# A change to a kernel

A Trainium2 kernel in Tile. Each change is traced through the code before it is run; then its result is given, and at the end why.

## The inputs

From the reference program:

~~~python
D_MODEL = 1024
BATCH = 1
SEQ = 512
DEPTH = 1
CHUNK = 64
N_META = 16
Q_BLOCK = 128
HEAD_DIM = 64
ROPE_DIM = HEAD_DIM // 4
ROPE_THETA = 500000.0
SB_HEADS = 8
DSA_HEADS = 8
KV_LATENT = 128
NOPE_DIM = HEAD_DIM - ROPE_DIM
IDX_HEADS = 8
IDX_DIM = 64
TOPK_MAX = 256
N_GROUPS = 4
EXP_PER_GROUP = 8
N_EXPERTS = N_GROUPS * EXP_PER_GROUP
TOP_E = 2
D_EXPERT = 512
EXPERT_BLOCK = 128
NORM_EPS = 1e-6
SB_W = SB_HEADS * HEAD_DIM
DSA_W = DSA_HEADS * HEAD_DIM
SPLITS = (SB_W, SB_W, SB_W, DSA_W, KV_LATENT, ROPE_DIM, IDX_HEADS * IDX_DIM, IDX_DIM, IDX_HEADS, D_MODEL, D_MODEL)
IN_WIDTH = 3 * SB_W + DSA_W + KV_LATENT + ROPE_DIM + IDX_HEADS * IDX_DIM + IDX_DIM + IDX_HEADS + 2 * D_MODEL
kernel_name = "hybrid_sb_dsa_hmoe_meta"
_drawn_inputs = setup_inputs
def setup_inputs(seed: int = 0) -> dict:
    key = jax.random.key(seed)
    ks = jax.random.split(key, 20)
    f32 = jnp.float32
    nrm = lambda k, shape, s: jax.random.normal(k, shape, f32) * s
    return {
        "x": nrm(ks[0], (BATCH, SEQ, D_MODEL), 1.0),
        "meta_tokens": nrm(ks[1], (N_META, D_MODEL), 1.0),
        "norm_mix_g": 1.0 + nrm(ks[2], (DEPTH, D_MODEL), 0.02),
        "w_in": nrm(ks[3], (DEPTH, D_MODEL, IN_WIDTH), D_MODEL ** -0.5),
        "w_uk": nrm(ks[4], (DEPTH, DSA_HEADS, KV_LATENT, NOPE_DIM), KV_LATENT ** -0.5),
        "w_uv": nrm(ks[5], (DEPTH, DSA_HEADS, KV_LATENT, HEAD_DIM), KV_LATENT ** -0.5),
        "w_up_a": nrm(ks[6], (DEPTH, SB_W, D_MODEL), SB_W ** -0.5),
        "w_up_b": nrm(ks[7], (DEPTH, DSA_W, D_MODEL), DSA_W ** -0.5),
        "w_o": nrm(ks[8], (DEPTH, D_MODEL, D_MODEL), D_MODEL ** -0.5),
        "norm_ffn_g": 1.0 + nrm(ks[9], (DEPTH, D_MODEL), 0.02),
        "w_group": nrm(ks[10], (DEPTH, D_MODEL, N_GROUPS), D_MODEL ** -0.5),
        "b_group": nrm(ks[11], (DEPTH, N_GROUPS), 0.01),
        "w_router": nrm(ks[12], (DEPTH, D_MODEL, N_EXPERTS), D_MODEL ** -0.5),
        "b_router": nrm(ks[13], (DEPTH, N_EXPERTS), 0.01),
        "w1": nrm(ks[14], (DEPTH, N_EXPERTS, D_MODEL, D_EXPERT), D_MODEL ** -0.5),
        "w3": nrm(ks[15], (DEPTH, N_EXPERTS, D_MODEL, D_EXPERT), D_MODEL ** -0.5),
        "w2": nrm(ks[16], (DEPTH, N_EXPERTS, D_EXPERT, D_MODEL), D_EXPERT ** -0.5),
        "norm_final_g": 1.0 + nrm(ks[17], (D_MODEL,), 0.02),
    }
def setup_inputs(seed=0):
    import zlib
    import numpy as np
    out = dict(_drawn_inputs(seed))
    spreads = {}
    factors = {'b_group': 3.206, 'b_router': 3.251, 'norm_final_g': 2.873}
    for name, (base, spread) in spreads.items():
        noise = np.random.default_rng([zlib.crc32(name.encode()), seed]).standard_normal(out[name].shape)
        drawn = base * np.exp(spread * noise) if base else spread * noise
        out[name] = __import__('jax').numpy.asarray(drawn.astype(out[name].dtype))
    for name, factor in factors.items():
        out[name] = (out[name] * factor).astype(out[name].dtype)
    return out
~~~

## The kernel

This version passes the check below. Parts that the changes do not touch are left out, as marked.

~~~python
from contextlib import ExitStack
import numpy as np
import concourse.bass as bass
import concourse.tile as tile
from concourse import mybir
from concourse._compat import with_exitstack
F32 = mybir.dt.float32
F32R = mybir.dt.float32r
F16 = mybir.dt.float16
BF16 = mybir.dt.bfloat16
I32 = mybir.dt.int32
U32 = mybir.dt.uint32
AF = mybir.ActivationFunctionType
ALU = mybir.AluOpType
AX = mybir.AxisListType
D = 1024
T = 512
NM = 16
NK = T + NM
NB = 4
NHEAD = 8
HD = 64
NE = 32
DE = 512
EPS = 1e-6
NEG = -1e30
SLOT = 4224
CAP = 64
MAX_OV = 16
O_QA, O_KA, O_VA, O_QB, O_CKV, O_QI, O_KI, O_GA, O_GB = 0, 512, 1024, 1536, 2048, 2192, 2704, 2776, 3800
C_ID, C_I128, C_COS, C_SIN, C_TOK, C_THR, C_TOKB, C_ONCE = 0, 128, 256, 296, 336, 344, 352, 360
C_MASK, C_ROPE, C_N = 360, 488, 616
def constants():
    c = np.zeros((128, C_N), np.float32)
    p = np.arange(128)
    c[:, C_ID:C_ID + 128] = np.eye(128)
    c[:, C_MASK:C_MASK + 128] = np.where(p[None, :] < p[:, None], 0.0, NEG)
    r, m = p[:, None], p[None, :]
    c[:, C_ROPE:C_ROPE + 128] = (r < 64) & (r % 32 < 16) & (m % 64 == r % 32)
    c[:, C_I128:C_I128 + 128] = p[None, :]
    half = 8
    inv = np.power(np.float32(500000.0), -(np.arange(half, dtype=np.float32) / np.float32(half))).astype(np.float32)
    for b in range(5):
        pos = (NM + 128 * b + p if b < 4 else p % 32).astype(np.float32)
        ang = (pos[:, None] * inv[None, :]).astype(np.float32)
        c[:, C_COS + 8 * b:C_COS + 8 * b + 8] = np.cos(ang)
        c[:, C_SIN + 8 * b:C_SIN + 8 * b + 8] = np.sin(ang)
    for b in range(4):
        c[:, C_TOK + b] = 128 * b + p + 1
        c[:, C_TOK + 4 + b] = T + 128 * b + p + 1
        c[:, C_TOKB + b] = p + 1
        c[:, C_TOKB + 4 + b] = 128 * b - 4096
    c[:, C_THR:C_THR + 7] = 64 * np.arange(1, 8)
    return c
def halves(n):
    return [(0, n)] if n <= 512 else [(0, n // 2), (n // 2, n)]
GATES_A = [4, 4, 4, 4]
TOPK = [(3,), (2,), (1, 0), ()]
FAR = NE - 2
LEAD = 5
class Body:
    def __init__(self, ctx, tc, aps):
        self.tc, self.nc = tc, tc.nc
        self.a = aps
        ent = ctx.enter_context
        self.cp = ent(tc.tile_pool(name="cp", bufs=1))
        self.big = ent(tc.tile_pool(name="big", bufs=1))
        self.sm = ent(tc.tile_pool(name="sm", bufs=2))
        self.ps = ent(tc.tile_pool(name="ps", bufs=1, space=bass.MemoryType.PSUM))
        self.dr = ent(tc.tile_pool(name="dr", bufs=1, space=bass.MemoryType.DRAM))
        self.n = 0
        self.loads = []
        self.issued = []
        self.taken = 0
        self.how = []
        self.pre = []
        self.la = 0
        self.ahead = 4
        self.low = None
        self.lows = 0
    def nm(self, s):
        self.n += 1
        return f"{s}{self.n}"
    def R(self, shape, dt=F32, s="r"):
        return self.big.tile(shape, dt, name=self.nm(s), tag="R", bufs=self.NR)
    def W(self, shape, dt=F32R, s="w"):
        return self.big.tile(shape, dt, name=self.nm(s), tag="W", bufs=self.NW)
    def P(self, shape, dt=F32, s="p"):
        return self.big.tile(shape, dt, name=self.nm(s), tag="P", bufs=self.NP)
    def A(self, shape, dt=F32, s="a"):
        return self.big.tile(shape, dt, name=self.nm(s), tag="A", bufs=self.NA)
    def H(self, shape, dt=F32, s="h"):
        return self.big.tile(shape, dt, name=self.nm(s), tag="H", bufs=self.NH)
    NR, NW, NP, NA, NH = 24, 11, 5, 4, 8
    def mm(self):
        return self.ps.tile([128, 512], F32, name=self.nm("mm"), tag="mm", bufs=5)
    def tr(self):
        return self.ps.tile([128, 512], F32, name=self.nm("tr"), tag="tr", bufs=2)
    def av(self):
        return self.ps.tile([128, 512], F32, name=self.nm("av"), tag="av", bufs=1)
    def S(self, shape, dt=F32, s="s", bufs=2, tag=None):
        return self.sm.tile(shape, dt, name=self.nm(s), tag=tag or s, bufs=bufs)
    def C(self, shape, dt=F32, s="c"):
        return self.cp.tile(shape, dt, name=self.nm(s), tag=self.nm(s), bufs=1)
    def queue(self, shape, *pieces, how=None, tile=None):
        self.loads.append((shape, pieces, tile or self.R))
        self.how.append(how or {})
    def run_ahead(self, n=None):
        want = min(len(self.loads), self.taken + (self.ahead if n is None else n))
        while len(self.issued) < want:
            shape, pieces, tile = self.loads[len(self.issued)]
            t = tile(shape, F32, "raw")
            for dst, src in pieces:
                self.nc.sync.dma_start(dst(t), src)
            self.issued.append(t)
    def take(self):
        self.run_ahead(max(self.ahead, 1))
        t = self.issued[self.taken]
        self.issued[self.taken] = None
        self.taken += 1
        self.run_ahead()
        return t
    def one(self):
        return self.pull(1)[0]
    def pull(self, k):
        while len(self.pre) < k + self.la and self.taken < len(self.loads):
            how = self.how[self.taken]
            raw = self.take()
            self.pre.append(raw if how == "raw" else self.split(raw, **how))
        r, self.pre = self.pre[:k], self.pre[k:]
        return r
    def lead(self, k=1):
        for _ in range(k):
            while self.taken < len(self.loads) and self.how[self.taken] == "raw":
                self.pre.append([self.take()])
            hi = None
            if self.taken < len(self.loads):
                raw = self.take()
                hi = self.W([128] + list(raw.shape[1:]))
                self.nc.scalar.activation(hi, raw, AF.Copy)
            self.lower()
            if hi is not None:
                self.low = raw, [hi]
                self.pre.append(self.low[1])
    def lower(self):
        if self.low:
            raw, parts = self.low
            self.lows += 1
            lo = (self.P if self.lows > 16 and self.lows % 6 == 0 else self.W)([128] + list(raw.shape[1:]), F32R, "lo")
            self.nc.vector.tensor_tensor(lo, raw, parts[0].bitcast(F32), ALU.subtract)
            parts.append(lo)
            self.low = None
    def next(self):
        if not self.pre:
            self.lead()
        parts = self.pre.pop(0)
        if self.low and self.low[1] is parts:
            self.lower()
        return parts
    def split(self, raw, n=None, eng=None):
        nc = self.nc
        hi, lo = [self.W([128] + list(raw.shape[1:])) for _ in range(2)]
        r, h, l = (raw, hi, lo) if n is None else [t[:, :, :n] for t in (raw, hi, lo)]
        nc.scalar.activation(h, r, AF.Copy)
        (eng or nc.vector).tensor_tensor(l, r, h.bitcast(F32), ALU.subtract)
        return hi, lo
    def pair_split(self, hi, lo, src, scale=None):
        if scale is None:
            self.nc.scalar.activation(hi, src, AF.Copy)
            return self.nc.vector.tensor_tensor(lo, src, hi.bitcast(F32), ALU.subtract)
        else:
            self.nc.scalar.activation(hi, src, AF.Copy, scale=scale)
            self.nc.vector.scalar_tensor_tensor(lo, src, scale, hi.bitcast(F32), op0=ALU.mult, op1=ALU.subtract)
    def setup(self):
# ... lines 175 to 192 left out
        self.gat = [self.dr.tile([128, 8, 512], F32, name=f"gate{i}", tag=f"gate{i}") for i in range(2)]
        self.u2d = self.dr.tile([T, D], F32, name="u2d", tag="u2d")
        self.y2d = self.dr.tile([2 * T, D], F32, name="y2d", tag="y2d")
        win = a["w_in"].rearrange("(c p) n -> p c n", p=128)
        def unit(*cols, eng=None):
            for kh in range(2):
                pc, at = [], 0
                for c0, n in cols:
                    pc.append((lambda t, at=at, n=n: t[:, :, at:at + n],
                               win[:, 4 * kh:4 * kh + 4, c0:c0 + n]))
                    at += n
                self.queue([128, 4, 256], *pc, how=dict(n=at) if at < 256 else dict(eng=eng))
        def unit128(c0):
            self.queue([128, 8, 128], (lambda t: t, win[:, :, c0:c0 + 128]), how=dict(eng=nc.gpsimd) if c0 >= O_GA else None)
# ... lines 207 to 215 left out
        def gates(k):
            nonlocal n
            for i in range(n, n + k):
                unit128((O_GA if i < 8 else O_GB) + 128 * (i % 8))
            n += k
        def ups(w):
            v = a[w].rearrange("(c p) n -> p c n", p=128)
            for nh in range(2):
                for kp in range(2):
                    self.queue([128, 2, 512], (lambda t: t, v[:, 2 * kp:2 * kp + 2, 512 * nh:512 * nh + 512]))
                yield
# ... lines 227 to 247 left out
        order = []
        for e in range(NE):
            last = iter(pcs[e - 1][8:] if e > 0 else [])
            for g, (piece, c) in enumerate(zip(pcs[e][:8], self.spread(e))):
                order.append(piece)
                order += [next(last) for _ in range(c)]
        order += pcs[NE - 1][8:]
        for i, (shape, src, how) in enumerate(order):
            self.queue(shape, (lambda t: t, src), how=how, tile=self.P if 8 <= i < 8 + self.NP else None)
    def experts(self):
        return [i // 2 + 16 * (i % 2) for i in range(NE)]
    def spread(self, e):
        if e == 0:
            return [0] * 8
        return [0, 0, 0, 1, 1, 0, 1, 1]
    def expert_pieces(self, w1, w3, w2):
        r = []
        for w in (w1, w3):
            v = w.rearrange("(p c) f -> p c f", p=128)
            for g in range(4):
                r.append(([128, 2, 512], v[:, 2 * g:2 * g + 2, :], None))
        v = w2.rearrange("(p c) f -> p c f", p=128)
        for g in range(4):
            r.append(([128, 1, 1024], v[:, g:g + 1, :], "raw"))
        return r
    def rstd(self, x, rows=128):
        nc = self.nc
        junk = self.A([128, D], F32, "junk")
        ss = self.S([128, 1], F32, "ss")
        nc.scalar.activation(junk[:rows], x, AF.Square, accum_out=ss[:rows])
        ms = self.S([128, 1], F32, "ms")
        nc.vector.tensor_scalar(ms[:rows], ss[:rows], 1.0 / D, EPS, op0=ALU.mult, op1=ALU.add)
        rs = self.S([128, 1], F32, "rs")
        nc.gpsimd.tensor_tensor(rs[:rows], ms[:rows], self.nhalf[:rows], ALU.pow)
        return rs
    def warm(self):
        nc = self.nc
        z = self.H([128, 512], BF16, "zero")
        nc.vector.memset(z, 0.0)
        p = self.mm()
        for i in range(10):
            nc.tensor.matmul(p, z[:, 0:128], z, start=True, stop=True)
    def stage_u(self):
        nc, a = self.nc, self.a
# ... lines 292 to 300 left out
        for b in range(NB):
            t = self.R([128, D], F32, "x")
            nc.sync.dma_start(t, a["x"][128 * b:128 * b + 128])
            xs.append(t)
            self.run_ahead(1 if b < 2 else 0)
        self.run_ahead()
        gp = self.tr()
        nc.tensor.transpose(gp[:, 0:8], g8, self.idt[:8, :8])
        gt = self.S([128, 8], F32, "g2t")
# ... lines 310 to 312 left out
        for b in range(NB + 1):
# ... lines 314 to 317 left out
            for q in range(2):
                p = self.tr()
                for i in range(4):
                    c = 4 * q + i
# ... lines 322 to 332 left out
    def ust(self, c, b):
        if b < NB:
            cols = slice(NM + 128 * b, NM + 128 * b + 128)
            return self.uH[c // 2][:, c % 2, cols], self.uL[c // 2][:, c % 2, cols]
        return self.umH[:, c, :], self.umL[:, c, :]
    def proj_nat(self, blocks, n, evac):
        nc = self.nc
        w = self.pull(2)
        for i, b in enumerate(blocks):
            if i % 2 == 0:
                pt = self.mm()
            o = pt[:, 256 * (i % 2):256 * (i % 2) + n]
            for c in range(8):
                hi, lo = w[c // 4]
                sh, sl = self.ust(c, b)
                for k, (s, m) in enumerate(((sh, hi), (sh, lo), (sl, hi))):
                    nc.tensor.matmul(o, s, m[:, c % 4, :n], start=(c == 0 and k == 0), stop=(c == 7 and k == 2))
            evac(b, o)
    def proj_t(self, evac, keys=False):
        nc = self.nc
        hi, lo = self.pull(1)[0]
        for x0, x1 in [(0, 264), (264, 528)] if keys else [(NM, NK)]:
            p = self.mm()
            for c in range(8):
                uh, ul = self.uH[c // 2][:, c % 2, x0:x1], self.uL[c // 2][:, c % 2, x0:x1]
                for k, (s, m) in enumerate(((hi, uh), (hi, ul), (lo, uh))):
                    nc.tensor.matmul(p[:, :x1 - x0], s[:, c, :], m, start=(c == 0 and k == 0), stop=(c == 7 and k == 2))
            evac(x0, x1, p[:, :x1 - x0])
    def rope(self, o1, o2, x1, x2, cos, sin, shape):
# ... lines 362 to 374 left out
    def cossin(self, b0, nb):
        r = []
        for c in (C_COS, C_SIN):
            r.append(self.cs[:, c + 8 * b0:c + 8 * (b0 + nb)].rearrange("p (b f) -> p b f", b=nb))
        return r
    def stage_c(self):
# ... lines 381 to 384 left out
        def evac(b, p):
            nc.scalar.activation(cn[:, b, :] if b < NB else cm[:, 0, :], p, AF.Copy)
# ... lines 387 to 435 left out
    def q_pair_from_nat(self, t, g, scale):
        p = self.tr()
        for b in range(4):
            self.nc.tensor.transpose(p[:, 128 * b:128 * b + 128], t[b // 2][:, b % 2, 128 * g:128 * g + 128], self.idt)
        return self.q_pair(p, scale)
    def q_pair(self, p, scale):
        q = self.P([128, 2, 512], F32R, "Q")
        nc = self.nc
        for i, (s, d) in enumerate(((slice(0, 64), slice(64, 128)), (slice(64, 128), slice(0, 64)))):
            nc.scalar.activation(q[s, i], p[s], AF.Copy, scale=scale)
            nc.vector.scalar_tensor_tensor(q[d, i], p[s], scale, q[s, i].bitcast(F32), op0=ALU.mult, op1=ALU.subtract)
        return q
    def logits(self, q, i, j, hl, diag=False):
        nc = self.nc
        r = []
# ... lines 451 to 461 left out
    OFF = [0, 144, 416, 816]
    def stage_scores(self):
        nc = self.nc
        self.sc = self.cp.tile([128, 1344], F32, name="score", tag="score", bufs=1)
# ... lines 466 to 502 left out
    def v_tiles(self):
        v = [self.R([128, 8, 128], F32R, "V") for _ in range(4)]
        vm = self.R([128, 8, 128], F32R, "VM")
        self.nc.gpsimd.memset(vm.bitcast(F32), 0.0)
        return v, vm
    def v_put(self, v, vm, b, p, h0, nh):
        src = p.rearrange("p (h f) -> p h f", h=nh)
        if b < NB:
            self.pair_split(v[b][:, h0:h0 + nh, 0:64], v[b][:, h0:h0 + nh, 64:128], src)
        else:
            for par in range(2):
                rows = slice(64 * par, 64 * par + 64)
                t = vm[rows, h0:h0 + nh, :].rearrange("p (g r) f -> p g r f", r=2)[:, :, par, :]
                s = src[rows].rearrange("p (g r) f -> p g r f", r=2)[:, :, par, :]
                self.pair_split(t[:, :, 0:64], t[:, :, 64:128], s)
# ... lines 518 to 555 left out
    def gate_unit(self):
        u = self.gate_n
        self.gate_n += 1
        nc = self.nc
        def evac(x0, x1, p):
            s = self.H([128, 512], F32, "gst")
            nc.scalar.activation(s, p, AF.Copy)
            nc.scalar.dma_start(self.gat[u // 8][:, u % 8, :], s)
        self.proj_t(evac)
    def a_values(self):
        v, vm = self.v_tiles()
        for u in range(2):
            self.proj_nat(list(range(5)), 256, lambda b, p: self.v_put(v, vm, b, p, 4 * u, 4))
        self.va = v, vm
        self.ya = []
# ... lines 571 to 575 left out
        def evk(x0, x1, p):
            for i in range(2):
                s = slice(64 * i, 64 * i + 64)
                for d in (s, slice(64 - 64 * i, 128 - 64 * i)):
                    nc.scalar.activation(hl[i][d, 0, x0:x1], p[s], AF.Copy)
                for d in (s, slice(64 - 64 * i, 128 - 64 * i)):
                    nc.vector.tensor_tensor(hl[i][d, 1, x0:x1], p[s], hl[i][s, 0, x0:x1].bitcast(F32), ALU.subtract)
        self.proj_t(evk, keys=True)
        return qs[0], hl
    WID = [NM + 128 * (j + 1) for j in range(4)]
    PLACE = {3: (0, 0), 2: (1, 0), 1: (2, 0), 0: (2, 544)}
    LEN = [1056, 800, 832]
    def view(self, t, j):
        k, o = self.PLACE[j]
        return t[k][:, o:o + 2 * self.WID[j]].rearrange("p (i n) -> p i n", i=2)
    def a_weights(self, q, hl):
# ... lines 592 to 595 left out
        for j in (3, 2, 1, 0):
            for i in range(2):
                for x0, x1, p in self.logits(q, i, j, hl[i], diag=True):
                    nc.scalar.activation(self.view(tl, j)[:, i, x0:x1], p, AF.Copy)
            k = self.PLACE[j][0]
# ... lines 601 to 619 left out
    def b_values(self):
# ... lines 621 to 626 left out
        for b in range(5):
            p = self.mm()
            if b < 4:
                s = [self.ckv[:, k, NM + 128 * b:NM + 128 * b + 128] for k in range(2)]
# ... lines 631 to 637 left out
    def b_keys(self):
        nc, a = self.nc, self.a
        uk = self.A([128, 8, 128], F32, "uk")
        nc.gpsimd.memset(uk, 0.0)
        for r in range(2):
            nc.scalar.dma_start(uk[:, :, 64 * r + 16:64 * r + 64], a["w_uk"].rearrange("h c n -> c h n"))
        self.uk = self.R([128, 8, 128], F32R, "ukH"), self.R([128, 8, 128], F32R, "ukL")
        self.pair_split(self.uk[0], self.uk[1], uk)
    def b_weights(self, nat, g):
# ... lines 647 to 650 left out
        for i in range(2):
            h = 2 * g + i
            hl = self.R([128, 2, NK], F32R, "HL")
            for x0, x1 in halves(NK):
                p = self.mm()[:, :x1 - x0]
                nc.tensor.matmul(p, ukH[:, h], self.ckv[:, 0, x0:x1], start=True, stop=False)
                nc.tensor.matmul(p, ukH[:, h], self.ckv[:, 1, x0:x1], start=False, stop=False)
                nc.tensor.matmul(p, ukL[:, h], self.ckv[:, 0, x0:x1], start=False, stop=False)
                nc.tensor.matmul(p, self.srope, self.kr[:, x0:x1], start=False, stop=True)
                self.pair_split(hl[:, 0, x0:x1], hl[:, 1, x0:x1], p)
            hls.append(hl)
        tl = [self.R([128, 1056], F32, "L") for _ in range(3)]
        for i in range(2):
# ... lines 664 to 682 left out
    def gate_load(self, br):
        gt = []
        for q in range(4):
            t = self.R([128, 2, 512], F32, "gate")
            self.nc.scalar.dma_start(t, self.gat[br][:, 2 * q:2 * q + 2, :])
            gt.append(t)
        for t in gt:
            self.nc.scalar.activation(t, t, AF.Tanh, scale=0.5)
        return gt
    def up_half(self, br, nh):
        nc = self.nc
        if br == 1 and nh == 0:
            self.zH, self.zL = [], []
        y = self.yb if br else self.ya
        w = self.pull(2)
        for d in range(4):
            dd = 4 * nh + d
            p = self.mm()
            for c in range(4):
                hi, lo = w[c // 2]
                wh, wl = hi[:, c % 2, 128 * d:128 * d + 128], lo[:, c % 2, 128 * d:128 * d + 128]
                for k, (s, m) in enumerate(((wh, 0), (wh, 1), (wl, 0))):
                    nc.tensor.matmul(p, s, y[c][:, m, :], start=(c == 0 and k == 0), stop=(c == 3 and k == 2))
            g = self.gt[br][dd // 2][:, dd % 2, :]
            nc.vector.scalar_tensor_tensor(g, g, 1.0, p, op0=ALU.add, op1=ALU.mult)
            if br == 1:
                o = self.gt[0][dd // 2][:, dd % 2, :]
                nc.gpsimd.tensor_tensor(o, o, g, ALU.add)
                if dd % 2 == 0:
                    self.zH.append(self.R([128, 2, 512], F32R, "zH"))
                    self.zL.append(self.R([128, 2, 512], F32R, "zL"))
                self.pair_split(self.zH[dd // 2][:, dd % 2, :], self.zL[dd // 2][:, dd % 2, :], o, 0.5)
    def stage_o(self):
        nc, a = self.nc, self.a
        self.h = []
        for b in range(NB):
            t = self.R([128, D], F32, "h")
            nc.scalar.dma_start(t, a["x"][128 * b:128 * b + 128])
            self.h.append(t)
        self.route_setup()
        self.ss = self.C([128, NB, 2], F32, "ss2")
# ... lines 724 to 727 left out
        for nh in range(2):
            w = self.pull(4)
            for b in range(NB):
                p = self.mm()
                for c in range(8):
                    hi, lo = w[c // 2]
                    sh, sl = self.zH[c // 2][:, c % 2, 128 * b:128 * b + 128], self.zL[c // 2][:, c % 2, 128 * b:128 * b + 128]
                    for k, (s, m) in enumerate(((sh, hi), (sh, lo), (sl, hi))):
                        nc.tensor.matmul(p, s, m[:, c % 2, :], start=(c == 0 and k == 0), stop=(c == 7 and k == 2))
                o = self.h[b][:, 512 * nh:512 * nh + 512]
                nc.vector.tensor_tensor(o, p, o, ALU.add)
# ... lines 739 to 742 left out
    def route_setup(self):
        nc, a, cs = self.nc, self.a, self.cs
        self.g2 = self.P([128, D], F32, "gffn")
        nc.scalar.dma_start(self.g2, a["norm_ffn_g"].partition_broadcast(128))
        wr = self.H([128, 8, 36], F32, "wr0")
        nc.scalar.dma_start(wr[:, :, 0:4], a["w_group"].rearrange("(c p) n -> p c n", p=128))
# ... lines 749 to 754 left out
        self.rt = self.cp.tile([128, 1344], F32, name="route", tag="score", bufs=1)
# ... lines 756 to 767 left out
        self.br = self.rt[:, 736:772]
        nc.scalar.dma_start(self.br[:, 0:4], a["b_group"].partition_broadcast(128))
        nc.scalar.dma_start(self.br[:, 4:36], a["b_router"].partition_broadcast(128))
    def router_half(self, b, nh, h):
        nc = self.nc
# ... lines 773 to 777 left out
        nc.scalar.activation(junk, h, AF.Square, accum_out=self.ss[:, b, nh:nh + 1])
        p = self.tr()
        for i in range(4):
            nc.tensor.transpose(p[:, 128 * i:128 * i + 128], h[:, 128 * i:128 * i + 128], self.idt)
        ut = self.A([128, 4, 128], F32, "hT")
        nc.vector.tensor_copy(ut.rearrange("p c n -> p (c n)"), p)
        lp = self.av()[:, 0:36]
        for c in range(4):
            nc.tensor.matmul(lp, ut[:, c, :], self.wr[:, 4 * nh + c, :], start=(c == 0), stop=(c == 3))
# ... lines 787 to 796 left out
    def choose(self):
# ... lines 798 to 826 left out
        self.columns()
        pp = self.av()
        for b in range(NB):
            o = pp[:, 32 * b:32 * b + 32]
            nc.tensor.matmul(o, self.trib, self.os[:, b, :], start=True, stop=(b == 0))
            for bb in range(b):
                nc.tensor.matmul(o, self.onesb, self.os[:, bb, :], start=False, stop=(bb == b - 1))
        nc.vector.scalar_tensor_tensor(self.val, pp[:, 0:128].rearrange("p (b e) -> p b e", b=NB), 1.0, self.os,
                                       op0=ALU.add, op1=ALU.mult)
    def columns(self):
        nc = self.nc
        ef = self.ef.rearrange("p b k -> p (b k)")
        self.par = self.S([128, 8], F32, "par", bufs=1)
        col = self.S([128, 8], F32, "col", bufs=1)
        nc.vector.tensor_scalar(self.par, ef, 16.0, None, op0=ALU.is_ge)
        nc.vector.scalar_tensor_tensor(col, self.par, -16.0, ef, op0=ALU.mult, op1=ALU.add)
        n2 = [128, 8, 16]
        self.cb = self.H(n2, F32, "cb")
        nc.vector.tensor_tensor(self.cb, self.cs[:, C_I128:C_I128 + 16].unsqueeze(1).to_broadcast(n2), col.unsqueeze(2).to_broadcast(n2), ALU.is_equal)
    def busy(self, n):
        p = self.mm()
        for _ in range(n):
            self.nc.tensor.matmul(p, self.idb, self.io512.bitcast(BF16)[:, 0:512], start=True, stop=True)
    def gates(self):
        nc = self.nc
        d = self.S([128, NB, 6], F32, "gd", bufs=1)
        nc.vector.tensor_tensor(d[:, :, 0:4], self.lg[:, :, 0:4], self.gm.unsqueeze(2).to_broadcast([128, NB, 4]), ALU.subtract)
        nc.vector.tensor_tensor(d[:, :, 4:6], self.e8[:, :, 0:2], self.e8[:, :, 0:1].to_broadcast([128, NB, 2]), ALU.subtract)
        nc.scalar.activation(d, d, AF.Exp)
        return d
    def tables(self, d):
# ... lines 858 to 882 left out
        nc.vector.tensor_tensor(cv, self.cb.unsqueeze(2).to_broadcast(n),
                                self.vec.rearrange("p b k n -> p (b k) n").unsqueeze(3).to_broadcast(n), ALU.mult)
        tp = self.av()[:, 0:64]
        for q in range(2):
            rh = self.H([128, 4, 128], F32, "rowoh")
            n = [128, 4, 128]
            nc.vector.tensor_tensor(rh, io.unsqueeze(1).to_broadcast(n), v[:, 4 * q:4 * q + 4].unsqueeze(2).to_broadcast(n), ALU.is_equal)
            for k in range(4):
                i = 4 * q + k
                nc.tensor.matmul(tp, rh[:, k, :], cv[:, i].rearrange("p k n -> p (k n)"), start=(i == 0), stop=(i == 7))
        self.lead(2)
        swish = self.S([128, 8], F32, "swish", bufs=1)
        nc.scalar.activation(swish, self.par, AF.Silu)
        self.tab = self.C([128, 2, 16], F32, "tab")
        nc.vector.tensor_copy(self.tab.rearrange("p k n -> p (k n)"), tp[:, 0:32])
        self.rss = self.C([64, 2, 16], F32, "rss")
        for r in range(2):
            nc.vector.tensor_copy(self.rss[:, r, :], tp[64 * r:64 * r + 64, 32:48])
        self.gate = self.C([128, 2, 16], F32, "gates")
        for r in range(2):
            for n in range(2):
                nc.vector.tensor_copy(self.gate[64 * n:64 * n + 64, r, :], tp[64 * r:64 * r + 64, 16:32])
        it = self.S([128, 16], F32, "itab", bufs=1)
        nc.vector.tensor_scalar(it, self.tab[:, 0], 0.0, 4095.0, op0=ALU.is_equal, op1=ALU.mult)
        self.tks = self.C([128, 2], F32, "tks")
        for r in range(2):
            for n in range(2):
                nc.vector.tensor_copy(self.tks[64 * n:64 * n + 64, r:r + 1], tp[64 * r:64 * r + 64, 15:16])
        self.idx = self.C([128, 16], I32, "idx")
        nc.vector.scalar_tensor_tensor(self.idx, self.tab[:, 0], -1.0, it, op0=ALU.add, op1=ALU.add)
        self.idy = self.C([128, 2, 16], I32, "idy")
        iy = self.S([128, 16], F32, "iy", bufs=1)
        nc.vector.scalar_tensor_tensor(iy, tp[:, 48:64], -1.0, it, op0=ALU.add, op1=ALU.add)
        for r in range(2):
            for n in range(2):
                nc.vector.tensor_scalar(self.idy[64 * n:64 * n + 64, r, :], iy[64 * r:64 * r + 64], 2.0, float(n), op0=ALU.mult, op1=ALU.add)
    def overflow(self):
        nc, cs = self.nc, self.cs
        cnt = self.av()[:, 0:32]
        for b in range(NB):
            nc.tensor.matmul(cnt, self.onesb, self.os[:, b, :], start=(b == 0), stop=(b == NB - 1))
        thr = cs[:, C_THR:C_THR + 7]
        gt = self.H([128, 32, 7], F32, "cgt")
        nc.vector.tensor_tensor(gt, cnt.unsqueeze(2).to_broadcast([128, 32, 7]), thr.unsqueeze(1).to_broadcast([128, 32, 7]), ALU.is_gt)
        ex = self.H([128, 32], F32, "extra")
        nc.vector.tensor_reduce(ex, gt, axis=AX.X, op=ALU.add)
        en = self.H([128, 32], F32, "exend")
        nc.vector.tensor_tensor_scan(en, ex, ex, 0.0, ALU.add, ALU.max)
        st = self.H([128, 32], F32, "exst")
        nc.vector.tensor_tensor(st, en, ex, ALU.subtract)
        self.nov = self.C([1, 1], I32, "nov")
        nc.vector.tensor_copy(self.nov, en[0:1, 31:32])
# ... lines 935 to 937 left out
        i0 = cs[:, C_I128:C_I128 + MAX_OV].unsqueeze(2).to_broadcast(sh)
        nc.vector.tensor_tensor(o1, i0, st.unsqueeze(1).to_broadcast(sh), ALU.is_ge)
        nc.vector.tensor_tensor(o2, i0, en.unsqueeze(1).to_broadcast(sh), ALU.is_lt)
        nc.vector.tensor_tensor(o1, o1, o2, ALU.mult)
        nc.vector.tensor_tensor(o2, o1, cs[:, C_I128:C_I128 + 32].unsqueeze(1).to_broadcast(sh), ALU.mult)
        self.ov = self.C([128, 2, MAX_OV], F32, "ov")
        nc.vector.tensor_reduce(self.ov[:, 0, :], o2, axis=AX.X, op=ALU.add)
        nc.vector.tensor_tensor(o2, i0, st.unsqueeze(1).to_broadcast(sh), ALU.subtract)
        nc.vector.tensor_tensor(o2, o1, o2, ALU.mult)
        nc.vector.tensor_reduce(self.ov[:, 1, :], o2, axis=AX.X, op=ALU.add)
# ... lines 948 to 950 left out
    def few_rows(self, val, nr):
# ... lines 952 to 956 left out
        nc.vector.tensor_tensor(s, i1, val.unsqueeze(3).to_broadcast(m), ALU.is_equal)
        tp = self.av()[0:n, 0:1]
        st = [s[:, b].rearrange("p r n -> p (r n)") for b in range(NB)]
        for b in range(NB):
            for k in range(2):
                nc.tensor.matmul(tp, st[b], self.tokb[:, NB * k + b:NB * k + b + 1], start=(b + k == 0), stop=(b + k == NB))
        ix = self.S([128, 1], I32, "ixr")
        self.last_dve = nc.vector.tensor_scalar(ix[0:n], tp, 4095.0, None, op0=ALU.add)
        return st, tp, ix
    def gather(self, x, ix, n):
        self.nc.gpsimd.indirect_dma_start(
            out=x[0:n], out_offset=None, in_=self.u2d[:, :],
            in_offset=bass.IndirectOffsetOnAxis(ap=ix, axis=0), bounds_check=T - 1, oob_is_err=False)
    def clear_far(self):
        z = self.R([128, D], F32, "z")
        self.nc.gpsimd.memset(z, 0.0)
        y = self.y2d.rearrange("(p a) d -> p a d", a=8)
        for a in range(0, 8, 2):
            self.nc.sync.dma_start(y[:, a:a + 2, :], z.unsqueeze(1).to_broadcast([128, 2, D]))
    def scatter(self, y, e):
        p, r = divmod(e, 2)
        self.nc.gpsimd.indirect_dma_start(
            out=self.y2d.rearrange("r (n d) -> (r n) d", n=2), out_offset=bass.IndirectOffsetOnAxis(ap=self.idy[:, r, p:p + 1], axis=0), in_=y,
            in_offset=None, bounds_check=4 * T - 1, oob_is_err=False)
    def fetch_far(self):
        self.back = []
        for b in range(NB):
            for k in range(2):
                t = self.R([128, D], F32, "back")
                r = T * k + 128 * b
                self.nc.gpsimd.dma_start(t, self.y2d[r:r + 128, :])
                self.back.append((self.h[b], t))
    def tokens(self, tk):
        st = self.H([128, T], F32R, "ST")
        self.nc.gpsimd.tensor_scalar(st, self.io512, tk, None, op0=ALU.is_equal)
        return st
    def x_turn(self, x):
        nc = self.nc
        xv = x.rearrange("t (p c) -> t c p", c=8)
        ps = []
        for q in range(2):
            p = self.tr()
            for i in range(4):
                nc.tensor.transpose(p[:, 128 * i:128 * i + 128], xv[:, 4 * q + i, :], self.idt)
            ps.append(p.rearrange("p (c r n) -> p c r n", c=4, r=2))
        return ps
    def x_split(self, ps, pool):
        xs = [pool([128, 4, 2, 2, 64], F32R, "xs") for _ in range(2)]
        for r in range(2):
            for t, src in zip(xs, ps):
                i = self.pair_split(t[:, :, r, 0, :], t[:, :, r, 1, :], src[:, :, r, :])
                if r == 0:
                    self.last_xs = i
        return xs
    def up_piece(self, p, xs, par, g, hi, lo):
        for c in range(2):
            st = xs[(2 * g + c) // 4][:, (2 * g + c) % 4, par].rearrange("p s n -> p (s n)")
            self.nc.tensor.matmul(p, st, hi[:, c, :], start=(g == 0 and c == 0), stop=False)
            self.nc.tensor.matmul(p, st, lo[:, c, :], start=False, stop=(g == 3 and c == 1))
    def low_rows(self, p):
        t = self.H([64, 512], F32, "etmp")
        self.nc.scalar.activation(t, p[64:128], AF.Copy)
        return t
    def up(self, xs, par, get):
        p = self.mm()
        for g in range(4):
            self.up_piece(p, xs, par, g, *get())
        t = self.low_rows(p)
        self.nc.vector.tensor_tensor(t, p[0:64], t, ALU.add)
        return t
    def gated(self, g1, g3, rs):
        hid = self.H([64, 512], F32, "hid")
        self.nc.vector.scalar_tensor_tensor(hid, g3, rs, g1, op0=ALU.mult, op1=ALU.mult)
        return hid.rearrange("t (p c) -> t c p", c=4)
    def turned(self, hid, r):
        nc = self.nc
        p = self.tr()
        for c in range(4):
            nc.tensor.transpose(p[:, 64 * c:64 * c + 64], hid[:, c, :], self.idt[:64, :64])
        t = self.hT[r]
        nc.scalar.activation(t, p[:, 0:256].rearrange("p (c n) -> p c n", c=4), AF.Copy)
        return t
    def down_piece(self, ht, w2, o, c):
        for n in range(2):
            self.nc.tensor.matmul(o[64 * n:64 * n + 64], ht[:, c, :], w2[:, 0, 512 * n:512 * n + 512], start=(c == 0), stop=(c == 3))
    def scaled(self, o, gate):
        y = self.R([128, 2, 512], F32R, "Y")
        self.pair_split(y[:, 0], y[:, 1], o, gate)
        return y
    def to_tokens(self, ps, b, st, y, first, last):
        for j in range(2):
            for n in range(2):
                r = slice(64 * n, 64 * n + 64)
                self.nc.tensor.matmul(ps[n], st[r, 128 * b:128 * b + 128], y[r, j, :], start=(first and j == 0), stop=(last and j == 1))
    def stage_moe(self):
        nc = self.nc
        self.hT = [self.H([128, 4, 64], F32, "hT") for _ in range(2)]
        with self.tc.manual_schedule(engines={nc.tensor.engine, nc.scalar.engine, nc.vector.engine}):
            _, _, ix = self.few_rows(self.val[:, :, 0::16], 2)
            self.gather(self.X[0], ix[:, 0:1], 128)
            self.busy(12)
            self.tables(self.gates())
            self.busy(8)
            self.lead(LEAD - 3)
            xs = self.x_split(self.x_turn(self.X[0]), self.A)
            self.lead()
            hid = None
            for e in range(NE):
                if e == NE - 1:
                    self.fetch_far()
                xs, hid = self.expert(e, xs, hid)
                if e == 5:
                    self.overflow()
            self.ending(hid)
        n = nc.values_load(self.nov[0:1, 0:1], min_val=0, max_val=MAX_OV - 1)
        with self.tc.For_i(0, n, 1) as i:
            self.overflow_block(i)
    def expert(self, e, xs, hid):
        nc = self.nc
        pr, par = divmod(e, 2)
        rs = self.rss[:, par, pr:pr + 1]
        nx, ht = xs, None
        if par == 0 and pr + 1 < NE // 2:
            self.gather(self.X[(pr + 1) % 2], self.idx[:, pr + 1:pr + 2], 128)
        c = 0
        for g, k in enumerate(self.spread(e)):
            if g % 4 == 0:
                p = self.mm()
            self.up_piece(p, xs, par, g % 4, *self.next())
            if g == 2 and hid is not None:
                ht = self.turned(hid, (e - 1) % 2)
            if g % 4 == 3:
                t = self.low_rows(p)
                nc.vector.tensor_tensor(t, p[0:64], t, ALU.add)
            if g == 7:
                hid = self.gated(g1, t, rs)
            self.lead()
            if g == 3:
                g1 = t
                nc.scalar.activation(g1, g1, AF.Silu, scale=rs)
                if par == 1 and e < NE - 1:
                    ps = self.x_turn(self.X[(pr + 1) % 2])
            if g == 5 and par == 1 and e < NE - 1:
                nx = self.x_split(ps, self.A if pr % 2 else self.P)
            if ht is not None:
                for _ in range(k):
                    if c == 0:
                        o = self.mm()
                    self.down_piece(ht, self.next()[0], o, c)
                    c += 1
        if c == 4 and e - 1 < FAR:
            self.far(o, e - 1)
        elif c == 4:
            self.o = o
        return nx, hid
    def far(self, o, e):
        p, r = divmod(e, 2)
        gate = self.gate[:, r, p:p + 1]
        y = self.H([128, 512], F32, "far")
        if r:
            self.nc.vector.tensor_scalar(y, o, gate, None, op0=ALU.mult)
        else:
            self.nc.scalar.activation(y, o, AF.Copy, scale=gate)
        self.scatter(y, e)
    def ending(self, hid):
        nc = self.nc
        p = NE // 2 - 1
        self.gf = self.A([128, D], F32, "gfin")
        nc.gpsimd.dma_start(self.gf, self.a["norm_final_g"].partition_broadcast(128))
        st = [self.tokens(self.tks[:, r:r + 1]) for r in range(2)]
        y = [self.scaled(self.o, self.gate[:, 0, p:p + 1])]
        ht = self.turned(hid, 1)
        for h, back in self.back:
            nc.vector.tensor_tensor(h, back, h, ALU.add)
        o = self.mm()
        for c in range(4):
            self.down_piece(ht, self.next()[0], o, c)
        y.append(self.scaled(o, self.gate[:, 1, p:p + 1]))
        ps = [[self.mm() for _ in range(2)], [self.mm() for _ in range(2)], [self.tr() for _ in range(2)]]
        for b in range(3):
            self.to_tokens(ps[b], b, st[0], y[0], True, False)
        self.norm_setup()
        for b in range(NB):
            if b == 3:
                ps.append([self.mm(), self.av()])
                self.to_tokens(ps[b], b, st[0], y[0], True, False)
            self.to_tokens(ps[b], b, st[1], y[1], False, b < 2)
            h = [self.h[b][:, 512 * n:512 * n + 512] for n in range(2)]
            for n in range(2):
                if b < 2:
                    nc.vector.tensor_tensor(h[n], ps[b][n], h[n], ALU.add)
                else:
                    nc.tensor.matmul(ps[b][n], self.idt, h[n], start=False, stop=True)
            self.norm(b, h if b < 2 else ps[b])
        for b in range(2, NB):
            for n in range(2):
                nc.scalar.activation(self.h[b][:, 512 * n:512 * n + 512], ps[b][n], AF.Copy)
    def norm_setup(self):
        self.ss = self.S([128, NB, 2], F32, "sso", bufs=1)
    def norm(self, b, h):
        nc, a, ss = self.nc, self.a, self.ss
        for n in range(2):
            junk = self.H([128, 512], F32, "junk")
            nc.scalar.activation(junk, h[n], AF.Square, scale=1.0 / 32, accum_out=ss[:, b, n:n + 1])
            if n == 0:
                nc.gpsimd.tensor_scalar(ss[:, b, 0:1], ss[:, b, 0:1], EPS, None, op0=ALU.add)
        ms = self.S([128, 1], F32, "ms2")
        nc.gpsimd.tensor_tensor(ms, ss[:, b, 1:2], ss[:, b, 0:1], ALU.add)
        rs = self.S([128, 1], F32, "rs2")
        nc.gpsimd.tensor_tensor(rs, ms, self.nhalf, ALU.pow)
        o = self.R([128, D], F32, "out")
        for n in range(2):
            c = slice(512 * n, 512 * n + 512)
            nc.vector.scalar_tensor_tensor(o[:, c], h[n], rs[:, 0:1], self.gf[:, c], op0=ALU.mult, op1=ALU.mult)
        nc.sync.dma_start(a["out"][128 * b:128 * b + 128, :], o)
    def overflow_block(self, i):
        nc, a, cs = self.nc, self.a, self.cs
        e = nc.sync.value_load(self.ove[0:1, bass.ds(i, 1)], min_val=0, max_val=NE - 1)
        ov = self.S([128, 2], F32, "ovi", bufs=1)
        for k in range(2):
# ... lines 1177 to 1192 left out
        _, _, ix = self.few_rows(val.unsqueeze(2), 1)
# ... lines 1194 to 1196 left out
        nc.vector.tensor_tensor(one, cs[:, C_I128 + 1:C_I128 + 1 + CAP].unsqueeze(1).to_broadcast(m), val.unsqueeze(2).to_broadcast(m), ALU.is_equal)
        gp = self.av()[0:64, 0:3]
        for b in range(NB):
            nc.tensor.matmul(gp, one[:, b], gt[:, b], start=(b == 0), stop=(b == NB - 1))
        gs = self.S([128, 3], F32, "gs", bufs=1)
        for n in range(2):
            nc.vector.tensor_copy(gs[64 * n:64 * n + 64], gp)
        st = self.tokens(gs[:, 2:3])
        xs = self.x_split(self.x_turn(self.X[0]), self.A)
        w = [a[k][bass.ds(e, 1)].rearrange("o r f -> (o r) f") for k in ("w1", "w3", "w2")]
        pieces = iter(self.expert_pieces(*w))
        def get():
            shape, src, how = next(pieces)
            t = self.R(shape, F32, "raw")
            nc.sync.dma_start(t, src)
            return t if how == "raw" else self.split(t)
        g1 = self.up(xs, 0, get)
        nc.scalar.activation(g1, g1, AF.Silu, scale=gs[0:64, 1:2])
        ht = self.turned(self.gated(g1, self.up(xs, 0, get), gs[0:64, 1:2]), 0)
        o = self.mm()
        for c in range(4):
            self.down_piece(ht, get(), o, c)
        y = self.scaled(o, gs[:, 0:1])
        self.norm_setup()
        for b in range(NB):
            ps = [self.mm() for _ in range(2)]
            self.to_tokens(ps, b, st, y, True, True)
            h = [self.h[b][:, 512 * n:512 * n + 512] for n in range(2)]
            for n in range(2):
                nc.vector.tensor_tensor(h[n], ps[n], h[n], ALU.add)
            self.norm(b, h)
@with_exitstack
def block_kernel(ctx: ExitStack, tc: tile.TileContext, **aps):
# ... lines 1230 to 1248 left out
        for _ in range(GATES_A[g]):
# ... lines 1250 to 1254 left out
    for g in range(4):
# ... lines 1256 to 1263 left out
        aw = nxt
    s.gt.append(s.gate_load(1))
    s.up_half(1, 0)
    s.up_half(1, 1)
# ... lines 1268 to 1271 left out
_INS = ["x", "meta_tokens", "norm_mix_g", "w_in", "w_uk", "w_uv", "w_up_a", "w_up_b", "w_o", "norm_ffn_g",
        "w_group", "b_group", "w_router", "b_router", "w1", "w3", "w2", "norm_final_g"]
_LAYERED = ("norm_mix_g", "w_in", "w_uk", "w_uv", "w_up_a", "w_up_b", "w_o", "norm_ffn_g",
            "w_group", "b_group", "w_router", "b_router", "w1", "w3", "w2", "x")
def kernel(**inputs):
    import numpy as _np
    import concourse.bacc as _bacc
    from concourse.bass_utils import run_bass_kernel_spmd as _run
    nc = _bacc.Bacc("TRN2", target_bir_lowering=False, num_devices=1)
    arrays, aps = {}, {}
    for name in _INS:
        a = _np.ascontiguousarray(inputs[name])
        arrays[f"in_{name}"] = a
        ap = nc.dram_tensor(f"in_{name}", a.shape, mybir.dt.from_np(a.dtype), kind="ExternalInput").ap()
# ... lines 1286 to 1288 left out
    aps["consts"] = nc.dram_tensor("in_consts", c.shape, F32, kind="ExternalInput").ap()
    out = nc.dram_tensor("out", (1, T, D), F32, kind="ExternalOutput").ap()
    aps["out"] = out[0]
    with tile.TileContext(nc, schedule_with_timeline_sim=True) as tc:
        block_kernel(tc, **aps)
    r = _run(nc, [arrays], core_ids=[0])
    return r.results[0]["out"]
~~~

## The check

Each version is built for the chip and then run in the instruction-level simulator with its race detector on. The run must end, and the outputs must be finite and agree with the reference within bounds. A version can fail by a data race, a semaphore race, a deadlock, NaN or inf, wrong values, a read of memory that it has not written, or a refusal by the build. The simulator fills memory that was never written with NaN and refuses most reads of bytes that still belong to an earlier tile. Tile gives a tile its slot at its first write; tiles of one tag take their slots in the order in which the code first writes them, while other ready work may be reordered; a deadlock over slots is found when the kernel is built.

## Change 1, to the kernel above

~~~diff
--- before.py
+++ after.py
@@ -56,7 +56,7 @@
     return [(0, n)] if n <= 512 else [(0, n // 2), (n // 2, n)]
 GATES_A = [4, 4, 4, 4]
 TOPK = [(3,), (2,), (1, 0), ()]
-FAR = NE - 2
+FAR = NE - 3
 LEAD = 5
 class Body:
     def __init__(self, ctx, tc, aps):
@@ -904,10 +904,10 @@
                 nc.vector.tensor_copy(self.gate[64 * n:64 * n + 64, r, :], tp[64 * r:64 * r + 64, 16:32])
         it = self.S([128, 16], F32, "itab", bufs=1)
         nc.vector.tensor_scalar(it, self.tab[:, 0], 0.0, 4095.0, op0=ALU.is_equal, op1=ALU.mult)
-        self.tks = self.C([128, 2], F32, "tks")
+        self.tks = self.C([128, 2, 2], F32, "tks")
         for r in range(2):
             for n in range(2):
-                nc.vector.tensor_copy(self.tks[64 * n:64 * n + 64, r:r + 1], tp[64 * r:64 * r + 64, 15:16])
+                nc.vector.tensor_copy(self.tks[64 * n:64 * n + 64, r, :], tp[64 * r:64 * r + 64, 14:16])
         self.idx = self.C([128, 16], I32, "idx")
         nc.vector.scalar_tensor_tensor(self.idx, self.tab[:, 0], -1.0, it, op0=ALU.add, op1=ALU.add)
         self.idy = self.C([128, 2, 16], I32, "idy")
@@ -979,6 +979,9 @@
             out=self.y2d.rearrange("r (n d) -> (r n) d", n=2), out_offset=bass.IndirectOffsetOnAxis(ap=self.idy[:, r, p:p + 1], axis=0), in_=y,
             in_offset=None, bounds_check=4 * T - 1, oob_is_err=False)
     def fetch_far(self):
+        self.kept = []
+        self.gf = self.A([128, D], F32, "gfin")
+        self.nc.gpsimd.dma_start(self.gf, self.a["norm_final_g"].partition_broadcast(128))
         self.back = []
         for b in range(NB):
             for k in range(2):
@@ -986,8 +989,8 @@
                 r = T * k + 128 * b
                 self.nc.gpsimd.dma_start(t, self.y2d[r:r + 128, :])
                 self.back.append((self.h[b], t))
-    def tokens(self, tk):
-        st = self.H([128, T], F32R, "ST")
+    def tokens(self, tk, st=None):
+        st = self.A([128, T], F32R, "ST") if st is None else st
         self.nc.gpsimd.tensor_scalar(st, self.io512, tk, None, op0=ALU.is_equal)
         return st
     def x_turn(self, x):
@@ -1040,7 +1043,7 @@
         for n in range(2):
             self.nc.tensor.matmul(o[64 * n:64 * n + 64], ht[:, c, :], w2[:, 0, 512 * n:512 * n + 512], start=(c == 0), stop=(c == 3))
     def scaled(self, o, gate):
-        y = self.R([128, 2, 512], F32R, "Y")
+        y = self.P([128, 2, 512], F32R, "Y")
         self.pair_split(y[:, 0], y[:, 1], o, gate)
         return y
     def to_tokens(self, ps, b, st, y, first, last):
@@ -1062,7 +1065,7 @@
             self.lead()
             hid = None
             for e in range(NE):
-                if e == NE - 1:
+                if e == FAR + 1:
                     self.fetch_far()
                 xs, hid = self.expert(e, xs, hid)
                 if e == 5:
@@ -1091,6 +1094,9 @@
             if g == 7:
                 hid = self.gated(g1, t, rs)
             self.lead()
+            if e == NE - 1 and g >= 4:
+                for h, back in self.back[2 * g - 8:2 * g - 6]:
+                    nc.vector.tensor_tensor(h, back, h, ALU.add)
             if g == 3:
                 g1 = t
                 nc.scalar.activation(g1, g1, AF.Silu, scale=rs)
@@ -1107,8 +1113,15 @@
         if c == 4 and e - 1 < FAR:
             self.far(o, e - 1)
         elif c == 4:
-            self.o = o
+            self.near(o, e - 1)
         return nx, hid
+    def near(self, o, e):
+        p, r = divmod(e, 2)
+        k = e - FAR
+        if k % 2 == 0:
+            self.sts = self.A([128, 2, T], F32R, "ST")
+        st = self.tokens(self.tks[:, r, p - NE // 2 + 2:p - NE // 2 + 3], self.sts[:, k % 2])
+        self.kept.append((st, self.scaled(o, self.gate[:, r, p:p + 1])))
     def far(self, o, e):
         p, r = divmod(e, 2)
         gate = self.gate[:, r, p:p + 1]
@@ -1120,27 +1133,28 @@
         self.scatter(y, e)
     def ending(self, hid):
         nc = self.nc
-        p = NE // 2 - 1
-        self.gf = self.A([128, D], F32, "gfin")
-        nc.gpsimd.dma_start(self.gf, self.a["norm_final_g"].partition_broadcast(128))
-        st = [self.tokens(self.tks[:, r:r + 1]) for r in range(2)]
-        y = [self.scaled(self.o, self.gate[:, 0, p:p + 1])]
+        (s29, y29), (s30, y30) = self.kept
+        ps = [[self.mm(), self.mm()], [self.mm(), self.av()]]
+        for b in range(2):
+            self.to_tokens(ps[b], b, s29, y29, True, False)
         ht = self.turned(hid, 1)
-        for h, back in self.back:
-            nc.vector.tensor_tensor(h, back, h, ALU.add)
+        for b in range(2):
+            self.to_tokens(ps[b], b, s30, y30, False, False)
         o = self.mm()
         for c in range(4):
             self.down_piece(ht, self.next()[0], o, c)
-        y.append(self.scaled(o, self.gate[:, 1, p:p + 1]))
-        ps = [[self.mm() for _ in range(2)], [self.mm() for _ in range(2)], [self.tr() for _ in range(2)]]
-        for b in range(3):
-            self.to_tokens(ps[b], b, st[0], y[0], True, False)
+        self.near(o, NE - 1)
+        s31, y31 = self.kept[-1]
+        ps.append([self.mm(), self.tr()])
+        self.to_tokens(ps[2], 2, s29, y29, True, False)
+        self.to_tokens(ps[2], 2, s30, y30, False, False)
         self.norm_setup()
         for b in range(NB):
-            if b == 3:
-                ps.append([self.mm(), self.av()])
-                self.to_tokens(ps[b], b, st[0], y[0], True, False)
-            self.to_tokens(ps[b], b, st[1], y[1], False, b < 2)
+            if b == 2:
+                ps.append([self.mm(), self.tr()])
+                self.to_tokens(ps[3], 3, s29, y29, True, False)
+                self.to_tokens(ps[3], 3, s30, y30, False, False)
+            self.to_tokens(ps[b], b, s31, y31, False, b < 2)
             h = [self.h[b][:, 512 * n:512 * n + 512] for n in range(2)]
             for n in range(2):
                 if b < 2:
~~~

### Trace

1. The hunks in order:
 - `FAR` goes from 30 to 29.
 - `tks` becomes [128,2,2], filled from `tp` columns 14:16.
 - `fetch_far` creates `kept` and loads `gf` (tag A).
 - `tokens` allocates from A instead of H, or writes a given slice.
 - `scaled` allocates from P instead of R.
 - `fetch_far` runs at e = `FAR + 1` = 30.
 - `back` is added to `h` inside expert 31, g = 4..7.
 - `near` is new: tag A for `sts`, tag P for Y.
 - `ending` sums three experts with a new layout of the mm, tr and av banks.

2. Which experts go where? `expert(e)` finishes the down product of e-1. `far` takes 0..28 (`e - 1 < FAR`). `near` takes 29 in `expert(30)`, 30 in `expert(31)`, and 31 in `ending`. Every index is covered once. `self.kept = []` runs before `expert(30)`, hence before the first append. `ending` unpacks exactly two entries and then reads `kept[-1]` after `near(o, NE - 1)`.

3. Indices in `near`:
 - e=29: p=14, r=1, column 14-16+2 = 0, which is `tp` column 14.
 - e=30: p=15, r=0, column 1, which is `tp` column 15.
 - e=31: p=15, r=1, column 1.

 The copy `self.tks[64 * n:64 * n + 64, r, :]` is [64,2] from [64,2], and both halves n are written. The scalar is [128,1] fp32 in SBUF, which GpSimd may read; `io512` and the output are SBUF too. `gate[:, r, p:p+1]` exists for all 16 p.

4. Is expert 29's share lost or counted twice? It is no longer scattered. `clear_far` zeroes 128·8 = 1024 rows, all of `y2d`, so its rows read back as zero and `near` alone supplies the share. The call site of `clear_far` is in left-out code and is untouched. Are all scatters ahead of the fetch? Scatter 28 is written at the end of `expert(29)`, before `fetch_far`, and reads of `y2d` are ordered behind it by the tracked dependency. No later `scatter` exists.

5. The adds in expert 31: g=4 takes `back[0:2]`, g=5 `[2:4]`, g=6 `[4:6]`, g=7 `[6:8]`. These are eight tiles, two per b. Each goes into its own `h` before any read of `h` in `ending`. Both operands are [128,1024] fp32 from partition 0, so the add is legal on VectorE.

6. R slots, 24. Could `back`, now eight tiles held from expert 30 to expert 31 g=7, lock out weight loads? Held are `h` 4, `back` 8 and at most two X tiles (their pool is left out), leaving 10. At the start of expert 30 the pieces taken are about 8·30 + 5 w1/w3 and the w2 pieces up to expert 28, about 361 of 384, with more already issued by `ahead`. Those are first in tag order and are freed by the splits. Raw w2 pieces waiting in `pre` number only a few. Later raws wait behind `back`, but `back` needs only slots freed by splits of raws issued before it. No split ahead of those needs a later raw. The adds at g=4 therefore have a source that can arrive. Y no longer uses R, which lowers the load.

7. Does the Pool queue close a cycle? Pair 15 was gathered in expert 28, since `pr + 1 < NE // 2` fails at pr=15. No gather of the expert loop stands behind the fetch DMAs. `tokens` for 29 may wait behind them, but its result is read only in `ending`.

8. A slots, 4. `x_split` at e=27 (pr=13) takes two A for pair 14, last read in expert 29. Pair 15 is made at e=29 with pr=14 even, so in P. From e=30: `gf`, `sts` for 29/30, then a second `sts` for k=2. That is three, not counting X, whose pool is left out. Slice [:,1] is written at k=1 without touching [:,0]; k=2 gets a fresh tile. Each is 2·512·4 = 4096 bytes, the size of an `xs` tile, so the tag does not grow.

9. The overflow loop: `gf` stays live for `norm`, `tokens` now takes an A, and `x_split` takes two more. That is four, not counting X, whose pool is left out. Both `sts` are finished before the loop, since `ending` read them last. Some lines of `overflow_block` and `few_rows` are left out. The printed temporaries there (`one`, `val`, `gt`) feed `gp` or `few_rows`, whose last reads come before `st` is written, so none must outlive it. This count is tight but likely closes.

10. P slots, 5. Pair 15's `xs` holds 2 through expert 31 g=7. `y29` adds one at the end of expert 30. A `lo` enters P when `self.lows % 6 == 0`, with a lead of five pieces. Piece j+6 gets its `lo` after piece j has been used, so one is live: 4 in all. The last such `lo` is number 252, expert 31 g=3. `y30` is written after g=7, when `xs` and every `lo` have had their last readers written. `y31` makes three Y. No wait points forward. The loop's one Y finds P empty.

11. PSUM in `ending`. ps[0] takes mm, mm and ps[1] takes mm, av. `turned` takes one tr and releases it through the ScalarE copy. `o` is the fourth mm. `near` reads `o` on ScalarE and VectorE. ps[2] takes mm (fifth) and tr. At b=2, ps[3] takes mm and tr. The mm count is then 2+1+1+1 = 5 plus `o`, but `o` has been read, and by then ps[0] has been added to `h` and normed as well. tr holds two, av one. Earlier holders (p of expert 31, `o` of 30) were read by instructions placed before. Each wait points back.

12. Accumulation groups. For every bank: s29 with first=True gives `start` at j=0, s30 has neither flag, and s31 stops when b<2; otherwise the `idt` matmul has stop=True. ps[0] and ps[1] stay open while `turned` and `o` run. The Trainium skill's PSUM page says `first_mm` clears the bits of its own bank only, and these are separate tiles in separate banks. The two row halves n write different ones: `ps[n]` with rows 64n. So no row-tile pair shares a bank at the same time through `to_tokens`. Each output covers 128 partitions by 512 columns, so no bit outside the group matters.

13. Are ps[2] and ps[3] complete at their norm? At b=2 both get 29 and 30 before the s31 product. At b=3 ps[3] gets s31, then `idt` with `h`. `norm` reads them afterwards, and the final ScalarE copies fill `h` for the overflow loop. `gf` is loaded at e=30, ahead of `norm`.

14. Types: Y and ST remain F32R and are written by the same kinds of instruction. Slices `st[r, ...]` of `sts[:, k % 2]` are [64,128]; `y[r, j, :]` is [64,512]. K matches at 64, starting at partitions 0 or 64.

15. No fault emerged. The riskiest access is the `tokens` tile in tag A inside the overflow loop, where four slots are filled. Next is the earlier hold of eight `back` tiles in R, closed by the releases of step 6. The remaining doubt is in left-out allocations. The forecast is that the version passes.

Verdict before the run: it passes the check (chance of passing: 85 in 100).

### Result

The version passed the check.

## Why change 1 passed

A near version deadlocked:

~~~text
DeadlockException: Deadlock detected!
Tile Y2251_9418 (needed by I-9419, InstActivation from kernel.py::172) is waiting for a slot of tag 'R' of pool 'big' (bufs=24); all of that tag's slots are held by back2219_9310, back2220_9312, back2221_9314, back2222_9316, back2223_9318, back2224_9320, back2225_9322, back2226_9324, h897_4702, h898_4704, h899_4706, h900_4708, raw2175_9158, raw2176_9160, raw2181_9178, raw2182_9180, raw2185_9190, raw2189_9206, raw2190_9208, raw2194_9221, raw2195_9223, raw2202_9248, raw2205_9260, raw2210_9280.
If the tiles on a line above must be live at the same time, raise bufs= for their tag or give some of them another tag.
[cut]
~~~

From that version to this one:

~~~diff
--- before.py
+++ after.py
@@ -990,6 +990,6 @@
                 self.nc.gpsimd.dma_start(t, self.y2d[r:r + 128, :])
                 self.back.append((self.h[b], t))
-    def tokens(self, tk):
-        st = self.H([128, T], F32R, "ST")
+    def tokens(self, tk, st=None):
+        st = self.A([128, T], F32R, "ST") if st is None else st
         self.nc.gpsimd.tensor_scalar(st, self.io512, tk, None, op0=ALU.is_equal)
         return st
@@ -1044,5 +1044,5 @@
             self.nc.tensor.matmul(o[64 * n:64 * n + 64], ht[:, c, :], w2[:, 0, 512 * n:512 * n + 512], start=(c == 0), stop=(c == 3))
     def scaled(self, o, gate):
-        y = self.R([128, 2, 512], F32R, "Y")
+        y = self.P([128, 2, 512], F32R, "Y")
         self.pair_split(y[:, 0], y[:, 1], o, gate)
         return y
@@ -1118,5 +1118,8 @@
     def near(self, o, e):
         p, r = divmod(e, 2)
-        st = self.tokens(self.tks[:, r, p - NE // 2 + 2:p - NE // 2 + 3])
+        k = e - FAR
+        if k % 2 == 0:
+            self.sts = self.A([128, 2, T], F32R, "ST")
+        st = self.tokens(self.tks[:, r, p - NE // 2 + 2:p - NE // 2 + 3], self.sts[:, k % 2])
         self.kept.append((st, self.scaled(o, self.gate[:, r, p:p + 1])))
     def far(self, o, e):
~~~

The tightest place is tag R at the end of `expert(30)`. Counted from the code, and with every remaining piece already issued (which the printed `self.ahead = 4` alone would not give, so a left-out line must raise it), these tiles still have unread data there:
- 4 `h` tiles.
- 8 `back` tiles, first read in `expert(31)` at g=4.
- 12 raws: g5, g6 and g7 of expert 31 not yet taken, g4 pending in `self.low`, and four w2 pieces each for experts 30 and 31.

That makes 24, the whole of `NR`. The near version's message prints the same 4 + 8 + 12; which piece each raw is stays likely. There `scaled` said `y = self.R(`, so Y2251 was a 25th tile. Its writer, activation I-9419, stands before every reader that could free a holder, and `manual_schedule` keeps ScalarE, VectorE and TensorE in written order. The rule, from the message and the slot rules under "The check", is that a tile's first write waits for a slot of its tag.

`y = self.P([128, 2, 512], F32R, "Y")` takes Y out of R. P has five slots: two hold pair 15's `xs`, y29 is a third, and at most one `lo` is a fourth. y30 and y31 come after the last reads of `xs` and `lo` are written.

The moves in `tokens` and `near` put ST in A: `gf` and two `sts` are three tiles there. The message says nothing about H, so whether those moves were needed is not run.

On a chip. No chip run of this version is shown, and a pass in the simulator leaves that open.

The trace in hindsight. The forecast was right. Steps 6 and 10 decided it, but step 6 saw Y's move only as something that "lowers the load"; it was the difference between 24 and 25 tiles.

False in step 6:
- "leaving 10": the near version's holders include no X, so `h` and `back` leave 12.
- "`back` needs only slots freed by splits": w2 raws are never split, and `down_piece` matmuls free them.
- The w2 pieces "up to expert 28" give 361: `lead` has also taken one w2 piece of expert 29, so 8·30 + 5 + 117 = 362.

Step 6 also put no number on `ahead`. At the printed value of 4 only six raws would be held at the end of `expert(30)`; the message's twelve fit only if left-out lines raise it to at least 10. Step 15 said that the releases of step 6 close tag R; they did not in the near version, and what closes it here is that Y has left R. Step 9 rested on left-out lines of `overflow_block` and `few_rows` and called `one`, `val` and `gt` printed, though their allocations are not. The result settles the doubts about slots at build time.

To carry over. When long-lived tiles are fetched earlier into a tag that also holds prefetched weights, count that tag's unread tiles at each later first write under a manual schedule, raw pieces awaiting matmuls included, and check that a freeing read precedes that write.
